# A change to a kernel

A Trainium2 kernel in Tile. Each change is traced through the code before it is run; then its result is given, and at the end why.

## The inputs

From the reference program:

~~~python
D_MODEL = 1024
BATCH = 1
SEQ = 1024
DEPTH = 4
N_MIXERS = 4
EPS = 1e-6
CONV_WIDTH = 1024
CONV_K = 3
FOX_HEADS = 8
FOX_HEAD_DIM = 128
FOX_WIDTH = FOX_HEADS * FOX_HEAD_DIM
Q_BLOCK = 128
GDN_HEADS = 8
GDN_HEAD_DIM = 128
GDN_WIDTH = GDN_HEADS * GDN_HEAD_DIM
GDN_CONV_K = 4
GDN_CHUNK = 64
SWA_HEADS = 16
SWA_KV_HEADS = 4
SWA_GROUP = SWA_HEADS // SWA_KV_HEADS
SWA_HEAD_DIM = 64
SWA_WIDTH = SWA_HEADS * SWA_HEAD_DIM
SWA_KV_WIDTH = SWA_KV_HEADS * SWA_HEAD_DIM
WINDOW = 128
ROPE_THETA = 10000.0
N_CONV_LAYERS = (DEPTH + 3) // 4
N_FOX_LAYERS = (DEPTH + 2) // 4
N_GDN_LAYERS = (DEPTH + 1) // 4
N_SWA_LAYERS = DEPTH // 4
kernel_name = "hybrid_interleaved_mixers"
_drawn_inputs = setup_inputs
def setup_inputs(seed: int = 0) -> dict:
    key = jax.random.key(seed)
    ks = jax.random.split(key, 24)
    f32 = jnp.float32
    D = D_MODEL
    def lin(k, shape):
        return jax.random.normal(k, shape, f32) * (shape[-2] ** -0.5)
    x = jax.random.normal(ks[0], (BATCH, SEQ, D), f32)
    offset = jax.random.randint(ks[1], (BATCH, 1), 0, 1024, dtype=jnp.int32)
    positions = offset + jnp.arange(SEQ, dtype=jnp.int32)[None, :]
    norm_w = 1.0 + 0.1 * jax.random.normal(ks[2], (DEPTH, D), f32)
    final_norm_w = 1.0 + 0.1 * jax.random.normal(ks[3], (D,), f32)
    conv_w_in = lin(ks[4], (N_CONV_LAYERS, D, 4 * CONV_WIDTH))
    conv_w_conv = jax.random.normal(ks[5], (N_CONV_LAYERS, CONV_K, CONV_WIDTH), f32) * (CONV_K ** -0.5)
    conv_w_out = lin(ks[6], (N_CONV_LAYERS, CONV_WIDTH, D))
    fox_w_in = lin(ks[7], (N_FOX_LAYERS, D, 4 * FOX_WIDTH + FOX_HEADS))
    fox_b_f = jax.random.uniform(ks[8], (N_FOX_LAYERS, FOX_HEADS), f32, 1.0, 5.0)
    fox_w_out = lin(ks[9], (N_FOX_LAYERS, FOX_WIDTH, D))
    gdn_w_in = lin(ks[10], (N_GDN_LAYERS, D, 4 * GDN_WIDTH + 2 * GDN_HEADS))
    gdn_w_conv = jax.random.normal(ks[11], (N_GDN_LAYERS, GDN_CONV_K, 3 * GDN_WIDTH), f32) * (GDN_CONV_K ** -0.5)
    gdn_a_log = jnp.log(jax.random.uniform(ks[12], (N_GDN_LAYERS, GDN_HEADS), f32, 1.0, 16.0))
    dt = jnp.exp(jax.random.uniform(ks[13], (N_GDN_LAYERS, GDN_HEADS), f32, math.log(1e-3), math.log(1e-1)))
    gdn_dt_bias = dt + jnp.log(-jnp.expm1(-dt))
    gdn_norm_w = 1.0 + 0.1 * jax.random.normal(ks[14], (N_GDN_LAYERS, GDN_HEAD_DIM), f32)
    gdn_w_out = lin(ks[15], (N_GDN_LAYERS, GDN_WIDTH, D))
    swa_w_in = lin(ks[16], (N_SWA_LAYERS, D, 2 * SWA_WIDTH + 2 * SWA_KV_WIDTH))
    swa_sinks = 0.5 * jax.random.normal(ks[17], (N_SWA_LAYERS, SWA_HEADS), f32)
    swa_w_out = lin(ks[18], (N_SWA_LAYERS, SWA_WIDTH, D))
    return {"x": x, "positions": positions, "norm_w": norm_w, "final_norm_w": final_norm_w,
            "conv_w_in": conv_w_in, "conv_w_conv": conv_w_conv, "conv_w_out": conv_w_out,
            "fox_w_in": fox_w_in, "fox_b_f": fox_b_f, "fox_w_out": fox_w_out,
            "gdn_w_in": gdn_w_in, "gdn_w_conv": gdn_w_conv, "gdn_a_log": gdn_a_log, "gdn_dt_bias": gdn_dt_bias,
            "gdn_norm_w": gdn_norm_w, "gdn_w_out": gdn_w_out,
            "swa_w_in": swa_w_in, "swa_sinks": swa_sinks, "swa_w_out": swa_w_out}
def setup_inputs(seed=0):
    import zlib
    import numpy as np
    out = dict(_drawn_inputs(seed))
    spreads = {}
    factors = {'swa_sinks': 22.402}
    for name, (base, spread) in spreads.items():
        noise = np.random.default_rng([zlib.crc32(name.encode()), seed]).standard_normal(out[name].shape)
        drawn = base * np.exp(spread * noise) if base else spread * noise
        out[name] = __import__('jax').numpy.asarray(drawn.astype(out[name].dtype))
    for name, factor in factors.items():
        out[name] = (out[name] * factor).astype(out[name].dtype)
    return out
~~~

## The kernel

This version passes the check below. Parts that the changes do not touch are left out, as marked.

~~~python
import itertools
import math
from contextlib import ExitStack
import numpy as np
import concourse.bass as bass
import concourse.tile as tile
from concourse import bass_utils, mybir
from concourse.masks import make_identity
from concourse._compat import with_exitstack
F32 = mybir.dt.float32
F32R = mybir.dt.float32r
I32 = mybir.dt.int32
# ... lines 13 to 17 left out
P = 128
D = 1024
S = 1024
NC_ = D // P
NH = 2
HT = S // NH
# ... lines 24 to 26 left out
NB = 3
# ... lines 28 to 36 left out
class Core:
    def __init__(self, ctx, tc, a):
# ... lines 39 to 46 left out
        self.small = ec(tc.tile_pool(name="small", bufs=2))
        self.ps = ec(tc.tile_pool(name="ps", bufs=1, space=PSUM))
        self.dram = ec(tc.tile_pool(name="dram", bufs=1, space=DRAM))
# ... lines 50 to 93 left out
    def psum(self, tag, bufs=None):
# ... lines 95 to 130 left out
    def mixtures(self, p, layer):
# ... lines 132 to 138 left out
        def keep(m, t, hi, lo):
            nc.scalar.copy(hi, t)
            nc.vector.tensor_tensor(lo, t, hi.bitcast(F32), op=ALU.subtract)
            self.mix[m].append((hi, lo))
# ... lines 143 to 145 left out
        for i in range(4):
            t = first_half(i, self.tmp("xr" if i % 2 else "hf", 2))
            nc.vector.tensor_tensor(t, self.last[i], t, op=ALU.subtract)
            m0.append(t)
# ... lines 150 to 160 left out
        for i in range(4):
            m2.append(self.tmp("xr" if i % 2 else "hf", 2))
# ... lines 163 to 227 left out
    def tmp(self, name, bufs=1):
# ... lines 229 to 249 left out
    def rms_rows(self, rs):
        nc = self.nc
        dg = self.tmp("hf", 2).rearrange("p (b k) -> p b k", k=P)
        nc.vector.tensor_tensor(
            dg, self.ident[:, :].unsqueeze(1).broadcast_to([P, 4, P]),
            rs[:, 0:4].unsqueeze(2).broadcast_to([P, 4, P]), op=ALU.mult)
# ... lines 256 to 268 left out
    def start(self, layer, wsrc, st):
        nc = self.nc
        x = self.a["x"]
        E = mybir.EngineType
        scratch = itertools.cycle(("t", "e", "e", "e"))
        bufs = {"t": 2, "e": EB}
        xb, raws = [], []
        for b in range(8):
            xb.append(st.tile([P, D], F32, name="xb", bufs=8))
# ... lines 278 to 283 left out
            for i in {3: (0, 1, 2), 7: (3,)}.get(b, ()) if wsrc else ():
                raws.append(self.raw_wk(wsrc[i // 2][i % 2 * 512:(i % 2 + 1) * 512, :], P))
# ... lines 286 to 306 left out
        with self.tc.manual_schedule(engines={E.PE, E.Activation, E.DVE}):
            for half in range(NH):
                ssqs.append(self.small.tile([P, 4, 2], F32, name="ssq"))
# ... lines 310 to 326 left out
            self.pre.append([self.split_w(raw, P) for raw in raws[2:3]])
            for half in range(NH):
                lows = []
                for c in range(NC_ + 1):
                    if c < NC_:
# ... lines 332 to 342 left out
                        lows.append((c, hf))
                    if c:
                        e, hf = lows.pop(0)
# ... lines 346 to 352 left out
                    if half == 0 and c == 7:
                        rb = self.rms_rows(rs)
                        self.rb.append(rb)
# ... lines 356 to 361 left out
    def out_half(self, half, wload, nxt):
# ... lines 363 to 367 left out
        for fo in range(0 if half else 3):
            w = wload(fo)
            early.append((w, (yield from self.proj_steps(w, half, cs=range(NC_ - 1)))))
        if early:
            yield 0
        for fo in range(NC_):
            xr = self.tmp("xr", 2)
            nc.sync.dma_start(out=xr, in_=self.xd[fo][half])
            if early:
                w, ps = early.pop(0)
# ... lines 378 to 406 left out
    def out_last(self, wload):
# ... lines 408 to 411 left out
        for qr in range(2):
# ... lines 413 to 416 left out
            for i, fo in enumerate(order):
# ... lines 418 to 423 left out
                if ends:
                    ends.pop(0)()
# ... lines 426 to 437 left out
            ends.append(lambda acc=acc, rs=rs: rs.append(self.stats(acc, 2)))
            ends.append(lambda bs=bs, rs=rs: self.rows_late(ots, 1, bs, 0, rs[0]))
# ... lines 440 to 472 left out
def layer_conv(k, out):
# ... lines 474 to 476 left out
    with k.tc.tile_pool(name="cv", bufs=2) as p:
# ... lines 478 to 505 left out
        for f in range(2):
            w = {}
            for n, off in (("c", 1), ("v", 2), ("b", 0), ("z", 3)):
                c0 = off * 1024 + f * P
                w[n] = k.pre.pop(0) if k.pre else k.load_w(w_in[:, c0:c0 + P])
            u, ts = new_u(), []
            for h in range(2):
# ... lines 513 to 516 left out
                ts.append(t)
# ... lines 518 to 529 left out
        with k.tc.manual_schedule(engines={mybir.EngineType.PE}):
# ... lines 531 to 534 left out
            for n, (f, q) in enumerate(quads):
# ... lines 536 to 542 left out
                def operands():
                    if ready:
                        yield ready.pop(0)
# ... lines 546 to 588 left out
def layer_fox(k, out):
# ... lines 590 to 593 left out
    with k.tc.tile_pool(name="fx", bufs=1) as p:
# ... lines 595 to 608 left out
        def wvalues(hd):
            w = []
            c0 = 2048 + hd * P
            for j in range(4):
# ... lines 613 to 626 left out
                w.append((hi, lo))
# ... lines 628 to 657 left out
        def gates():
            nc.vector.tensor_tensor(fl, fl, bf.unsqueeze(1).broadcast_to([P, 8, 8]), op=ALU.add)
# ... lines 660 to 675 left out
        for hd in range(8):
            if hd == 0:
                ks, qs = ks0, qs0
                wv = wvalues(0)
                ks.append(finish(keys(wk_, 1)))
                qs.append(finish(queries(wq, 1)))
# ... lines 682 to 688 left out
            nc.sync.dma_start(out=c_b, in_=cd[hd:hd + 1, :].broadcast_to([P, S]))
            c_m = p.tile([P, 8, P], F32, name="c_m", bufs=1)
            nc.gpsimd.tensor_tensor(c_m, c_b.rearrange("p (b k) -> p b k", k=P),
                                    k.cmask.unsqueeze(1).broadcast_to([P, 8, P]), op=ALU.add)
# ... lines 693 to 701 left out
            for j in range(4):
                pq = []
                for i in (2 * j, 2 * j + 1):
                    pq.append(fox_probs(k, p, i, qs, ks, c_b, c_m))
                ov = k.psum("ov")
                qw = 2 * P
                for kk in range(j + 1):
# ... lines 709 to 712 left out
                    for kb in (2 * kk, 2 * kk + 1):
# ... lines 714 to 720 left out
                        offs.append((kb, off, at - off))
# ... lines 722 to 736 left out
def fox_probs(k, p, i, qs, ks, c_b, c_m):
# ... lines 738 to 747 left out
    for k0 in range(0, n, HT):
# ... lines 749 to 766 left out
        out.append((lg, w))
# ... lines 768 to 806 left out
def layer_swa(k, out):
    nc = k.nc
    w_in = k.a["swa_w_in"][0]
    with k.tc.tile_pool(name="sw", bufs=1) as p:
# ... lines 811 to 854 left out
        def split_keys(m, h):
            a = ka.pop(h)
# ... lines 857 to 866 left out
        def queries(w, g, h):
# ... lines 868 to 870 left out
            for u in range(2):
                q = p.tile([P, HT], F32R, name="qst", bufs=4)
                src = slice(u * 64, u * 64 + 64)
                hs = slice(odd * 64, odd * 64 + 64)
                ls = slice(64 - odd * 64, 128 - odd * 64)
                nc.scalar.copy(q[hs, :], a[src, :])
                if u == odd:
                    hsrc = q[hs, :]
# ... lines 879 to 883 left out
                pair.append(q)
# ... lines 885 to 916 left out
        for j in range(4):
# ... lines 918 to 923 left out
            wv.append((hi, lo))
# ... lines 925 to 929 left out
        with k.tc.manual_schedule(engines={mybir.EngineType.PE}):
            blks = {}
            def stage(n):
                if n in blks and next(blks[n], None) == "end":
                    del blks[n]
# ... lines 935 to 946 left out
            for n in range(64 + 4):
# ... lines 948 to 954 left out
                for s in range(3):
                    stage(n - (0, 2, 3)[s])
# ... lines 957 to 960 left out
                    if s == 2:
                        stage(n - 4)
# ... lines 963 to 975 left out
def swa_block(k, p, g, i, q, kk, vv, sk, band):
# ... lines 977 to 985 left out
    for kb in kbs:
        if runs and runs[-1][0] == kb // 4:
            runs[-1][2] += P
        else:
            runs.append([kb // 4, (kb % 4) * P, P])
# ... lines 991 to 999 left out
        hd = 2 * g + u
# ... lines 1001 to 1006 left out
    nc.gpsimd.tensor_tensor(lg[:, :, :n], lg[:, :, :n], st[:, 2, :].unsqueeze(2).broadcast_to([P, 2, n]), op=ALU.mult)
# ... lines 1008 to 1031 left out
class Gdn:
    def __init__(self, k, p):
# ... lines 1034 to 1037 left out
        self.kT_d, self.kd_d, self.E_d = dt("gkT"), dt("gkd"), dt("gE")
# ... lines 1039 to 1043 left out
    def gate_setup(self):
# ... lines 1045 to 1055 left out
        self.g_d, self.eg_d = (k.dram.tile([8, S], F32, name=n) for n in ("g_d", "eg_d"))
# ... lines 1057 to 1060 left out
    def gates(self):
# ... lines 1062 to 1064 left out
        for h in range(NH):
            ps = yield from k.proj_steps(self.wg, h, 16)
            lg.append(p.tile([P, HT], F32, name="cv", bufs=2)[0:16])
# ... lines 1068 to 1074 left out
        x, e, wt, q, eg = (tmp[:, i] for i in range(5))
        par = lambda i: pc[:, i, :].unsqueeze(2).broadcast_to([P, 8, 8])
# ... lines 1077 to 1098 left out
        nc.scalar.activation(flat(eg), ps[:, 0:64], AF.Exp)
# ... lines 1100 to 1102 left out
        nc.vector.scalar_tensor_tensor(cols[:, 2], beta, -1.0, eg, op0=ALU.mult, op1=ALU.mult)
        yield None
        for i, src in enumerate((G, eg)):
            nc.tensor.transpose(ps[0:64, 128 + i * P:128 + (i + 1) * P], flat(src), k.ident)
        for i, dst in enumerate((self.g_d, self.eg_d)):
# ... lines 1108 to 1113 left out
    def colb(self, q, hd, h):
        return self.col(q, hd, h).unsqueeze(2).broadcast_to([P, 4, P])
    def conv(self, w, grp, h, name, bufs):
        return finish(self.conv_steps(w, grp, h, name, bufs))
    def conv_steps(self, w, grp, h, name, bufs, cut=False):
# ... lines 1119 to 1154 left out
    def decay(self, hd, h):
        p, nc = self.p, self.nc
        b4 = lambda t: t.rearrange("p (c d) -> p c d", d=P)
        hs = slice(h * HT, (h + 1) * HT)
        E = p.tile([P, HT], F32, name="TT", bufs=NB)
        nc.sync.dma_start(out=E, in_=self.g_d[hd:hd + 1, hs].broadcast_to([P, HT]))
        yield
        nc.gpsimd.affine_select(out=b4(E), in_=b4(E), pattern=[[0, 4], [1, P]], compare_op=ALU.is_ge,
                                fill=-1e30, base=0, channel_multiplier=-1)
        yield
        for c in range(4):
            cs = slice(c * P, (c + 1) * P)
            nc.scalar.activation(E[:, cs], E[:, cs], AF.Exp, bias=self.col(1, hd, h)[:, c:c + 1])
        self.E[hd, h] = E
        yield
    def keys(self, hd, h, w):
        k, p, nc = self.k, self.p, self.nc
        b4 = lambda t: t.rearrange("p (c d) -> p c d", d=P)
        kr = yield from self.conv_steps(w, 8 + hd, h, "kT", NB, cut=True)
        yield
        nc.sync.dma_start(out=self.kT_d[hd][h], in_=kr)
        yield
        pt = self.to_tokens(kr)
        rk = self.sumsq(pt, "rk")
        nc.vector.tensor_scalar(rk, rk, EPS, None, op0=ALU.add)
        nc.gpsimd.tensor_tensor(rk, rk, k.mhalf[:, 0:4], op=ALU.pow)
        kq = p.tile([P, 4, 4], F32, name="kq", bufs=3)
        nc.vector.tensor_tensor(kq, self.cols[:, :, hd, h * 4:(h + 1) * 4],
                                rk.unsqueeze(1).broadcast_to([P, 4, 4]), op=ALU.mult)
        yield
        kd = p.tile([P, 4, P], F32, name="vb", bufs=2)
        for c in range(4):
            nc.scalar.mul(kd[:, c, :], pt[:, c, :], kq[:, 3, c:c + 1])
        nc.sync.dma_start(out=self.kd_d[hd][h], in_=kd)
        nc.gpsimd.tensor_copy(self.kg[:, hd * 2 + h, :], kq[:, 2, :])
        E = self.E.pop((hd, h))
        nc.gpsimd.tensor_tensor(b4(E), b4(E), rk.unsqueeze(2).broadcast_to([P, 4, P]), op=ALU.mult)
        nc.sync.dma_start(out=self.E_d[hd][h], in_=E)
        yield
        pb = k.psum("ov")
        nc.tensor.transpose(pb[0:4, 0:P], kq[:, 0, :], k.ident)
        row = p.tile([P, P], F32, name="sn", bufs=3)[0:4]
        nc.scalar.copy(row, pb[0:4, 0:P])
        nc.sync.dma_start(out=self.br_d[hd][h].rearrange("o (c t) -> (o c) t", t=P), in_=row)
        yield
        br = p.tile([P, HT], F32, name="qT", bufs=2)
        nc.sync.dma_start(out=br, in_=self.br_d[hd][h].broadcast_to([P, HT]))
        yield
        nc.gpsimd.tensor_tensor(br, br, E, op=ALU.mult)
        yield
        pa = k.psum("sc", 2)
        for c in range(4):
            cs = slice(c * P, (c + 1) * P)
            nc.tensor.matmul(pa[:, cs], kr[:, cs], kr[:, cs], start=True, stop=True)
        LT = p.tile([P, HT], F32, name="LT", bufs=3)
        nc.vector.tensor_tensor(LT, pa, br, op=ALU.mult)
        nc.sync.dma_start(out=self.chunks(self.LT_d[hd][h]), in_=LT.rearrange("p (c i) -> p c i", i=P))
        yield
        self.blocks(hd, h)
        yield
    def chunks(self, t):
        return bass.AP(tensor=t.tensor, offset=t.offset, ap=[[P, P], [P * 129, 4], [1, P]])
    def blocks(self, hd, h):
        if hd % 4 == 0 and h == 0:
            self.U = self.p.tile([P, 32, 32], F32, name="sU", bufs=2)
        at = (hd % 4) * 32 + h * 16
        src = self.LT_d[hd][h]
        diag = bass.AP(tensor=src.tensor, offset=src.offset, ap=[[32 * 129, 16], [P, 32], [1, 32]])
        self.nc.sync.dma_start(out=self.U[at:at + 16], in_=diag)
    def solve(self, b, U):
        p, nc = self.p, self.nc
        T = p.tile([P, 32, 32], F32, name="sT")
        nc.vector.memset(T, 0.0)
        nc.vector.memset(T.rearrange("p a b -> p (a b)")[:, 0:1024:33], 1.0)
        pr = p.tile([P, HT], F32, name="sp")
        for i in range(1, 32):
            step = HT // i
            for n0 in range(0, i, step):
                n1 = min(i, n0 + step)
                n = n1 - n0
                m = i - n0
                v = pr[:, :n * m].rearrange("p (n j) -> p n j", j=m)
                nc.vector.tensor_tensor(v, T[:, n0:i, n0:n1].rearrange("p j n -> p n j"),
                                        U[:, n0:i, i].unsqueeze(1).broadcast_to([P, n, m]), op=ALU.mult)
                yield
                nc.vector.tensor_reduce(T[:, i, n0:n1], v, axis=AX.X, op=ALU.add, negate=True)
            yield
        nc.sync.dma_start(out=self.T_d[b][0], in_=T)
        nc.vector.tensor_copy(U, T.rearrange("p i n -> p n i"))
        nc.sync.dma_start(out=self.T_d[b][1], in_=U)
        yield
    def advance(self, b, n):
        if b not in self.sol:
            self.sol[b] = self.solve(b, self.U)
        for _ in range(n):
            if next(self.sol[b], 0) == 0:
                break
    def loads(self, hd, h):
        k, p, nc = self.k, self.p, self.nc
        LT = p.tile([P, HT], F32, name="LT", bufs=3)
        nc.sync.dma_start(out=LT.rearrange("p (c i) -> p c i", i=P), in_=self.chunks(self.LT_d[hd][h]))
        TT = p.tile([P, 4, P], F32, name="TT", bufs=NB)
        nc.gpsimd.memset(TT, 0.0)
        T1 = p.tile([P, 4, 64], F32, name="T1", bufs=1)
        nc.gpsimd.memset(T1, 0.0)
        base = (hd % 4) * 32 + h * 16
        for q in range(4):
            qs = slice(32 * q, 32 * q + 32)
            src = [self.T_d[hd // 4][t][base:base + 16, :].rearrange("(c q) (r n) -> q r c n", q=4, n=32)[q] for t in range(2)]
            nc.sync.dma_start(out=TT[qs, :, qs], in_=src[1])
            if q < 3:
                nc.sync.dma_start(out=T1[qs, :, 32:64] if q == 1 else T1[qs, :, 0:32], in_=src[0])
        kT = p.tile([P, HT], F32, name="kT", bufs=NB)
        nc.sync.dma_start(out=kT, in_=self.kT_d[hd][h])
        return LT, TT, T1, kT
    def merge(self, LT, TT, T1):
        k, p, nc = self.k, self.p, self.nc
        LT = LT.rearrange("p (c i) -> p c i", i=P)
        ps = k.psum("pj")
        v32 = lambda a, rows: ps[rows, a:a + 128].rearrange("p (c n) -> p c n", n=32)
        fst = [slice(64 * q, 64 * q + 32) for q in range(2)]
        snd = [slice(64 * q + 32, 64 * q + 64) for q in range(2)]
        Q = p.tile([P, 4, 32], F32, name="Q", bufs=1)
        for q in range(2):
            for c in range(4):
                nc.tensor.matmul(v32(0, snd[q])[:, c, :], LT[fst[q], c, snd[q]], T1[fst[q], c, 0:32], start=True, stop=True)
        for q in range(2):
            nc.vector.tensor_scalar(Q[snd[q]], v32(0, snd[q]), -1.0, None, op0=ALU.mult)
        yield 16
        for c in range(4):
            nc.tensor.matmul(v32(128, snd[0])[:, c, :], TT[snd[0], c, snd[0]], Q[snd[0], c, :], start=True, stop=True)
        for q in range(2):
            for c in range(4):
                nc.tensor.matmul(v32(128, fst[q])[:, c, :], Q[snd[q], c, :], TT[snd[q], c, snd[q]], start=True, stop=True)
        nc.scalar.copy(T1[snd[0], :, 0:32], v32(128, snd[0]))
        for q in range(2):
            nc.scalar.copy(TT[fst[q], :, snd[q]], v32(128, fst[q]))
        yield 40
        lo, up = slice(0, 64), slice(64, 128)
        v64 = lambda rows: ps[rows, 256:512].rearrange("p (c n) -> p c n", n=64)
        for c in range(4):
            nc.tensor.matmul(v64(up)[:, c, :], LT[lo, c, up], T1[lo, c, :], start=True, stop=True)
        Q6 = p.tile([P, 4, 64], F32, name="Q6", bufs=1)
        nc.vector.tensor_scalar(Q6[up], v64(up), -1.0, None, op0=ALU.mult)
        yield 18
        for c in range(4):
            nc.tensor.matmul(v64(lo)[:, c, :], Q6[up, c, :], TT[up, c, up], start=True, stop=True)
        nc.scalar.copy(TT[lo, :, up], v64(lo))
        yield 44
    def wload(self, j, hd):
        if hd < 8:
            self.w[j] = self.k.load_w(self.w_in[:, j * 1024 + hd * P:j * 1024 + (hd + 1) * P])
    def prepare(self, hd, h):
# ... lines 1308 to 1317 stand in the diff
            while True:
                try:
                    yield next(steps)
                except StopIteration as e:
                    return e.value
                n += 1
                if n == vals:
                    yield from self.values()
# ... lines 1326 to 1331 stand in the diff
        if not first:
# ... lines 1333 to 1338 stand in the diff
        if nxt < 16:
            self.ahead.append(self.loads(nxt // 2, nxt % 2))
        sq = self.sumsq(self.to_tokens(q), "sq")
        nc.vector.tensor_scalar(sq, sq, EPS * 128.0, EPS * EPS * 128.0, op0=ALU.mult, op1=ALU.add)
        yield 43
        pq = k.psum("tr")
        for c in range(4):
            cs = slice(c * P, (c + 1) * P)
            nc.tensor.matmul(pq[:, cs], kT[:, cs], q[:, cs], start=True, stop=True)
            if c % 2:
                yield 43
        QK = p.tile([P, HT], F32, name="QK", bufs=2)
        nc.vector.tensor_tensor(QK, pq, E, op=ALU.mult)
        nc.gpsimd.tensor_tensor(q, q, eg, op=ALU.mult)
        self.vals.append((v, hd, h))
        self.prep[hd, h] = [kT, TT, q, sq, QK]
    def values(self):
        for v, hd, h in self.vals:
            vb = self.p.tile([P, 4, P], F32, name="vb", bufs=2)
            self.nc.vector.tensor_tensor(vb, self.to_tokens(v), self.colb(0, hd, h), op=ALU.mult)
            self.prep[hd, h].append(vb)
            yield 43
        self.vals = []
    def kd_load(self, n):
        if n < 64:
            kd = self.p.tile([P, P], F32, name="kd", bufs=3)
            self.nc.sync.dma_start(out=kd, in_=self.kd_d[n // 8][n // 4 % 2][:, (n % 4) * P:(n % 4 + 1) * P])
            self.kds.append(kd)
    def scan(self, hd, h):
        k, p, nc = self.k, self.p, self.nc
        kT, TT, qd, sq, QK, vb = self.prep.pop((hd, h))
        st = self.st if h else None
        so = p.tile([P, 4], F32, name="so", bufs=2)
        late = []
        for c in range(4):
            cs = slice(c * P, (c + 1) * P)
            n = h * 4 + c
            self.kd_load(hd * 8 + n + 2)
            kd = self.kds.pop(0)
            ps = k.psum("sc", 2)
            if st is None:
                r = vb[:, c, :]
            else:
                nc.tensor.matmul(ps[:, 0:P], kT[:, cs], st, start=True, stop=True)
                r = p.tile([P, P], F32, name="r", bufs=2)
                nc.vector.scalar_tensor_tensor(r, ps[:, 0:P], self.kg[:, hd * 2 + h, c:c + 1], vb[:, c, :],
                                               op0=ALU.mult, op1=ALU.add)
            yield MORE[0]
            nc.tensor.matmul(ps[:, P:2 * P], TT[:, c, :], r, start=True, stop=True)
            vn = p.tile([P, P], F32, name="vn", bufs=3)
            ins = nc.vector.tensor_copy(vn, ps[:, P:2 * P])
            with k.tc.issue_after(ins.ins):
                self.advance(1, 1)
            yield MORE[1]
            sn = None
            if n < 7:
                nc.tensor.matmul(ps[:, 2 * P:3 * P], kd, vn, start=True, stop=True)
                sn = p.tile([P, P], F32, name="sn", bufs=3)
                if st is None:
                    ins = nc.vector.tensor_copy(sn, ps[:, 2 * P:3 * P])
                else:
                    ins = nc.vector.scalar_tensor_tensor(sn, st, self.egl[:, hd, n:n + 1],
                                                         ps[:, 2 * P:3 * P], op0=ALU.mult, op1=ALU.add)
                with k.tc.issue_after(ins.ins):
                    self.advance(1, 1)
            late.append((c, st, vn))
            if c == 0:
                if self.tail:
                    yield from self.tail()
                ov = k.psum("ov")
            else:
                for e, s0, v0 in late:
                    es = slice(e * P, (e + 1) * P)
                    if s0 is not None:
                        nc.tensor.matmul(ov[:, es], qd[:, es], s0, start=True, stop=False)
                    nc.tensor.matmul(ov[:, es], QK[:, es], v0, start=(s0 is None), stop=True)
                for e, _, _ in late:
                    es = slice(e * P, (e + 1) * P)
                    jk = p.tile([P, P], F32, name="jk", bufs=1)
                    k.mark = nc.scalar.activation(jk, ov[:, es], AF.Square, accum_out=so[:, e:e + 1])
                late = []
            st = sn
            yield MORE[2]
        self.st = st
        nc.vector.scalar_tensor_tensor(so, so, 1.0 / 128.0, sq, op0=ALU.mult, op1=ALU.add)
        nc.gpsimd.tensor_tensor(so, so, k.mhalf[:, 0:4], op=ALU.pow)
        os_ = p.tile([P, 4, P], F32, name="os", bufs=1)
        nc.vector.tensor_tensor(os_, ov.rearrange("p (c d) -> p c d", d=P), so.unsqueeze(2).broadcast_to([P, 4, P]),
                                op=ALU.mult)
        def tail():
            pt = self.to_tokens(os_.rearrange("p c d -> p (c d)"))
            y = k.Y[hd][h]
            nc.vector.scalar_tensor_tensor(y, pt.rearrange("p c d -> p (c d)"), self.won, y, op0=ALU.mult, op1=ALU.mult)
            if hd == 7:
                k.split_y(7, h)
            yield
        self.tail = tail
FILL = 1300
HOPS = 13
ZF, ZL = 3, 8
ROWS = {10: (4, 4, 4), 11: (4, 4, 4), 12: (4, 4, 4), 13: (4, 3, 3), 14: (4, 3, 3), 15: (3, 3, 3), 16: (99,)}
LAG = 5
MORE = (25, 0, -25)
def layer_gdn(k, out):
    with k.tc.tile_pool(name="gd", bufs=1) as p:
        g = Gdn(k, p)
        g.E = {}
        g.prep, g.kds, g.ahead, g.w, g.vals, g.tail, g.sol = {}, [], [], {}, [], None, {}
        run = lambda it: [None for _ in it]
        zs = {}
        none = iter(())
        def zraw(c, j):
            raw = p.tile([P, 4, P], F32, name="LT", bufs=3) if j else p.tile([P, 4, P], F32, name="os")
            k.nc.sync.dma_start(out=raw, in_=g.w_in[j * 512:(j + 1) * 512, 3 * 1024 + c * P:3 * 1024 + (c + 1) * P]
                                .rearrange("(c p) n -> p c n", p=P))
            return raw
        def zsplit(c, raw):
            hi = p.tile([P, 4, P], F32R, name="cv", bufs=2)
            lo = p.tile([P, 4, P], F32R, name="QK", bufs=2)
            k.nc.scalar.copy(hi, raw)
            k.nc.gpsimd.tensor_tensor(lo, raw, hi.bitcast(F32), op=ALU.subtract)
            zs.setdefault(c, []).append((hi, lo))
        raws = []
        def gate(c, h):
            load = h and c < 7
            if load:
                raws.append(zraw(c + 1, 1))
            for i, u in enumerate(k.gate2_steps(zs[c], c, h)):
                if i == 0 and not h and 0 < c < 7:
                    raws.append(zraw(c + 1, 0))
                if load and i % 4 == 3:
                    zsplit(c + 1, raws.pop(0))
                yield u
        for c in range(2):
            zs[c] = k.load_w(g.w_in[:, 3 * 1024 + c * P:3 * 1024 + (c + 1) * P])
        yield from gate(0, 0)
        half = gate(1, 0)
        for _ in range(BEFORE_STATS + BEFORE_NORM + AFTER_NORM - 8):
            yield next(half)
        g.gate_setup()
        E_ = mybir.EngineType
        def take(it, n=1):
            for _ in range(n):
                next(it, None)
        stages = {}
        def stage(n, count=1):
            take(stages.get(n, none), count)
        with k.tc.manual_schedule(engines={E_.PE}):
            other = k.gate2_steps(zs[0], 0, 1)
            for _ in range(8):
                take(half, 1)
                take(other, 1)
            take(half, 1)
            take(other, 1)
            gts = g.gates()
            take(gts, 17)
            zfill = itertools.chain(gate(1, 1), *(gate(c, h) for c in range(2, 8) for h in range(NH)))
            g.wload(1, 0)
            fill = itertools.chain(*(g.prepare(i // 2, i % 2) for i in range(16)),
                                   itertools.islice(out, 6), g.values(), out)
            stages[0] = g.keys(0, 0, g.w[1])
            stage(0, 5)
            take(gts)
            stage(0, 4)
            take(zfill, 10)
            take(gts)
            take(zfill, 3)
            take(gts)
            stage(0)
            late = g.decay(0, 0)
# ... lines 1509 to 1539 stand in the diff
                solve()
                take(zfill if n < 17 else fill, ZF if n < 10 else ZL - ZL // 2 if n < 17 else 5)
# ... lines 1542 to 1558 stand in the diff
                    step(n)
            step(16)
            g.ahead.append(g.loads(0, 0))
# ... lines 1562 to 1568 stand in the diff
            for i in range(16):
                while len(g.prep.get((i // 2, i % 2), ())) < 6:
                    next(fill)
                for j, extra in enumerate(g.scan(i // 2, i % 2)):
                    if i == 14 and j < 7:
                        k.split_y(j, 0)
                    quota = FILL // HOPS + (extra or 0)
                    while done < quota:
                        c = next(fill)
                        done += c
                        if c == 0:
                            assert i == 15 and j > 3
                    done -= quota
            for _ in range(3):
                next(out)
            run(g.tail())
            with k.tc.issue_after(k.mark.ins):
                for c in range(7):
                    k.split_y(c, 1)
    yield
W_OUT = {0: "conv_w_out", 1: "fox_w_out", 2: "gdn_w_out", 3: "swa_w_out"}
LAYERS = {0: layer_conv, 1: layer_fox, 2: layer_gdn, 3: layer_swa}
@with_exitstack
def hybrid(ctx, tc, layers, *aps):
    a = dict(zip(_INS + ["rope_cols", "out"], aps))
    k = Core(ctx, tc, a)
    if layers[0] != 0:
        with tc.tile_pool(name="st", bufs=1) as p:
            k.start(layers[0], None, p)
            for c in range(NC_):
                k.residual(c)
    if 3 in layers and 0 not in layers:
        with tc.tile_pool(name="rt", bufs=1) as p:
            rope_tables(k, p)
    outs, body = [], []
    for i, l in enumerate(layers):
        last = i == len(layers) - 1
        wload = lambda fo, keep=None, eng=None, l=l: k.load_w(a[W_OUT[l]][0, :, fo * P:(fo + 1) * P], eng=eng, keep=keep)
        nxt = None if last else layers[i + 1]
        outs.append([k.out_half(0, wload, nxt), k.out_last(wload) if last else k.out_half(1, wload, nxt)])
        body.append(LAYERS[l](k, outs[i][0]))
    for i, (first, second) in enumerate(outs):
        finish(body[i])
        if i == len(layers) - 1:
            k.fin = ctx.enter_context(tc.tile_pool(name="fin", bufs=1))
            body.append(iter(()))
        with tc.manual_schedule(engines={mybir.EngineType.PE}):
            for steps, other in ((first, second), (second, body[i + 1])):
                for c in steps:
                    for _ in range(-c):
                        next(other, None)
_INS = ["x", "positions", "norm_w", "final_norm_w", "conv_w_in", "conv_w_conv", "conv_w_out",
        "fox_w_in", "fox_b_f", "fox_w_out", "gdn_w_in", "gdn_w_conv", "gdn_a_log", "gdn_dt_bias",
        "gdn_norm_w", "gdn_w_out", "swa_w_in", "swa_sinks", "swa_w_out"]
_OUTS = [((1, S, D), "float32")]
ALL = (0, 1, 2, 3)
def rope_cols():
    half = 32
    f = 10000.0 ** (-np.arange(half) / half)
    sg = np.concatenate([-2.0 * np.ones(half), 2.0 * np.ones(half)])
    return np.ascontiguousarray(np.stack([np.tile(f, 4), np.tile(sg, 2)], 1).astype(np.float32))
def kernel(**inputs):
    import concourse.bacc as _bacc
    from concourse.bass_utils import run_bass_kernel_spmd as _run
    nc = _bacc.Bacc("TRN2", target_bir_lowering=False, num_devices=1)
    arrays, args = {}, []
    for name in _INS:
        arr = np.ascontiguousarray(inputs[name])
        arrays[f"in_{name}_dram"] = arr
        args.append(nc.dram_tensor(f"in_{name}_dram", arr.shape, mybir.dt.from_np(arr.dtype), kind="ExternalInput").ap())
    cols = rope_cols()
    arrays["rope_cols_dram"] = cols
    args.append(nc.dram_tensor("rope_cols_dram", cols.shape, F32, kind="ExternalInput").ap())
    for i, (shape, dtype) in enumerate(_OUTS):
        args.append(nc.dram_tensor(f"out_{i}_dram", shape, mybir.dt.from_np(np.dtype(dtype)), kind="ExternalOutput").ap())
    with tile.TileContext(nc, schedule_with_timeline_sim=True) as tc:
        hybrid(tc, ALL, *args)
    r = _run(nc, [arrays], core_ids=[0])
    return r.results[0]["out_0_dram"]
~~~

## The check

Each version is built for the chip and then run in the instruction-level simulator with its race detector on. The run must end, and the outputs must be finite and agree with the reference within bounds. A version can fail by a data race, a semaphore race, a deadlock, NaN or inf, wrong values, a read of memory that it has not written, or a refusal by the build. The simulator fills memory that was never written with NaN and refuses most reads of bytes that still belong to an earlier tile. Tile gives a tile its slot at its first write; tiles of one tag take their slots in the order in which the code first writes them, while other ready work may be reordered; a deadlock over slots is found when the kernel is built.

## Change 1, to the kernel above

~~~diff
--- before.py
+++ after.py
@@ -1308,10 +1308,12 @@
         k, p, nc = self.k, self.p, self.nc
         hs = slice(h * HT, (h + 1) * HT)
         LT, TT, T1, kT = self.ahead.pop(0)
-        E = p.tile([P, HT], F32, name="LT", bufs=3)
-        nc.sync.dma_start(out=E, in_=self.E_d[hd][h])
-        eg = p.tile([P, HT], F32, name="LT", bufs=3)
-        nc.sync.dma_start(out=eg, in_=self.eg_d[hd:hd + 1, hs].broadcast_to([P, HT]))
+        def decays():
+            E = p.tile([P, HT], F32, name="LT", bufs=3)
+            nc.sync.dma_start(out=E, in_=self.E_d[hd][h])
+            eg = p.tile([P, HT], F32, name="LT", bufs=3)
+            nc.sync.dma_start(out=eg, in_=self.eg_d[hd:hd + 1, hs].broadcast_to([P, HT]))
+            return E, eg
         mg = self.merge(LT, TT, T1)
         def mixed(steps, vals, every):
             n = 0
@@ -1326,6 +1328,8 @@
                 if every and n % every == 0:
                     yield from itertools.islice(mg, 1)
         first = hd == 0
+        if not first:
+            E, eg = decays()
         q = yield from mixed(self.conv_steps(self.w[0], hd, h, "qT", 2), LAG, 0 if first else 2)
         if h:
             self.wload(0, hd + 1)
@@ -1333,6 +1337,8 @@
             yield from mg
         v = yield from mixed(self.conv_steps(self.w[2], 16 + hd, h, "cv", 2), 0, 2)
         yield from mg
+        if first:
+            E, eg = decays()
         if h:
             self.wload(2, hd + 1)
         nxt = hd * 2 + h + 1
@@ -1509,31 +1515,31 @@
             take(late)
             def step(n):
                 hd, h = n // 2, n % 2
-                dec = decs.pop(0)
+                dec = g.decay(hd, h) if n < 16 else none
                 if n < 16:
                     cur = stages[n] = g.keys(hd, h, g.w[1])
                 else:
                     cur = zfill if n == 16 else fill
                 rows = list(ROWS.get(n, ()))
                 solve = lambda: rows and g.advance(0, rows.pop(0))
-                stage(n - 3)
                 if n < 15 and h:
                     wraw = kraw.pop(0)
                     g.w[1] = [k.split_w(r, P) for r in wraw]
-                if n > 1:
-                    take(dec)
                 take(cur, 2)
+                stage(n - 3)
+                take(dec)
+                take(cur, 3)
+                stage(n - 3)
                 stage(n - 2)
-                take(cur, 3)
-                stage(n - 2)
-                stage(n - 3)
                 solve()
                 if n in ROWS:
                     take(zfill, ZL // 2)
                 take(cur, 4 if n < 16 else 3)
+                stage(n - 3)
+                stage(n - 2)
                 if n == 1:
                     take(late, 2)
-                    take(dec)
+                take(dec)
                 stage(n - 1, 2)
                 if n < 14 and not h:
                     kraw.append([k.raw_wk(g.w_in[j * 512:(j + 1) * 512, 1024 + (hd + 1) * P:1024 + (hd + 2) * P], P) for j in range(2)])
@@ -1542,17 +1548,12 @@
                 take(dec)
                 if n < 16:
                     take(cur)
-                stage(n - 2)
                 stage(n - 1)
-                decs.append(g.decay((n + 1) // 2, (n + 1) % 2) if n < 15 else none)
-                take(decs[0])
                 solve()
                 if n == 14:
                     g.wload(0, 0)
                 if n == 15:
                     g.wload(2, 0)
-            decs = [g.decay(0, 1)]
-            take(decs[0])
             kraw = [[k.raw_wk(g.w_in[j * 512:(j + 1) * 512, 1024 + P:1024 + 2 * P], P) for j in range(2)]]
             with k.tc.manual_schedule(engines={E_.Activation, E_.Pool}):
                 for n in range(1, 16):
@@ -1562,7 +1563,7 @@
             for j in range(2):
                 g.kd_load(j)
             step(17)
-            stage(15, 2)
+            stage(15, 3)
             take(zfill, 30)
             g.advance(1, 24)
             done = 0
~~~

### Trace

1. The diff in order.
 - `prepare`: the loads of `E` and `eg` (tag "LT", bufs 3) move into `decays()`. It is called before the first conv when `hd > 0`, and after `yield from mg` when `hd == 0`.
 - `step`, start: `dec` is now `g.decay(hd, h)` made inside step n (tag "TT", bufs 3). Previously it was made at the end of step n-1.
 - `step`, middle: the `stage(n - 3)`, `stage(n - 2)` and `take(dec)` calls move. `n-3` now has three calls and `n-2` two; before it was two and three.
 - `step`, end: the late `stage(n - 2)` and the `decs` list go, and so does the pre-loop `decs`.
 - After `step(17)`: `stage(15, 2)` becomes `stage(15, 3)`.

2. How many resumptions does each `keys` generator get?
 - New: step n gives 2+3+4+1 = 10. Step n+1 gives `stage(n - 1, 2)` and `stage(n - 1)`, reaching 13. Step n+2 gives 2, reaching 15. Step n+3 gives 3, reaching 18.
 - Old: 10, 13, then 3 gives 16, then 2 gives 18.
 - Key block 0 gets 5+4+1 = 10 before the loop and then follows the same table.
 - Block 15 in the new code: 10, 13 at step 16, 15 at step 17, then `stage(15, 3)` makes 18. The totals agree.

3. What does each resumption do? After `conv_steps` returns, `keys` has nine yields of its own. The body of `conv_steps` is left out, so its yield count K is not printed. Both versions give exactly 18, and the last call was raised from 2 to 3 to keep that number. This fits K = 9, with `self.blocks(hd, h)` run by the 18th resumption. A larger K would leave block 15 without its `blocks` in the passing code. With K = 8 the 17th would do it, and the third call in `stage(15, 3)` would be spare. The numbering below takes K = 9:
 - 11 stores `kT_d`
 - 12 makes `kq`
 - 13 pops `self.E`
 - 14 transposes `kq`
 - 15 loads `br`
 - 16 multiplies `br` by E
 - 17 makes LT
 - 18 runs `blocks`

4. Is `self.E[hd, h]` set before the pop? `decay` needs three resumptions, and step n contains three `take(dec)`, the last before `take(cur)`. The pop is the 13th resumption, in step n+1. For block 0, `take(late)` and `take(late, 2)` both precede the final `stage(0)` of step 1. The key is always present.

5. Does "TT" with three slots hold? E(n) is first written at the first `take(dec)` of step n, just after `stage(n - 3)`, which is the 16th resumption of block n-3: `nc.gpsimd.tensor_tensor(br, br, E, op=ALU.mult)`, the last read of E(n-3). Only n-2, n-1 and n are then live. At n = 3, E(3) takes the slot of E(0) after that read. After step 16, E(14) and E(15) are live, and `g.loads(0, 0)` takes the third slot, since E(13) was finished at the start of that step. No slot cycle appears.

6. "kT", three slots: the final tensor comes from the conv, whose write line is left out. The 17th resumption of n-3, which reads `kr` last, now follows `take(cur, 5)` in total but precedes `take(cur, 4)`. A write after the projection's eight contraction blocks would come later than that. "qT", two slots: `br` of block n-3 is last read at resumption 17, the second `stage(n - 3)`, ahead of the `br` load of block n-2 in that step. "kq", three slots: it lives from resumption 12 to 14, so at most two overlap.

7. `solve` consumes what `blocks` writes. `blocks` loads 16 partitions at a time: `at = (hd % 4) * 32 + h * 16`, into `self.U[at:at + 16]`. Batch 0 needs blocks n = 0 to 7; n = 7 (hd 3, h 1) fills 96+16 = 112 to 127. `ROWS` begins at 10 with `(4, 4, 4)`, so the first `solve()` of step 10 runs `g.advance(0, 4)`, creating `self.solve(0, self.U)`. Is block 7's load emitted by then?
 - Old step 10: `stage(n - 3)` at the start is resumption 17 of block 7. A second `stage(n - 3)` stands directly before `solve()` and is resumption 18, which runs `blocks(3, 1)`. The tile was full.
 - New step 10: block 7 enters at 15 (10 in step 7, 13 after step 8, 15 after step 9). The first `stage(7)` is 16. The second is 17, making LT and storing it to `LT_d`. Then come `stage(8)` and `solve()`. The third `stage(7)`, resumption 18, stands after `take(cur, 4 ...)`, below `solve()`.

8. What do those four rows read? The first resumption of `solve` sets T by memset and then issues, for i = 1, `nc.vector.tensor_tensor(v, ..., U[:, n0:i, i].unsqueeze(1).broadcast_to([P, n, m]), op=ALU.mult)`. That is U[:, 0:1, 1] over all 128 partitions. Partitions 0 to 111 were loaded by blocks 0 to 6, block 6 in step 9. Partitions 112 to 127 of this "sU" tile have no writer emitted yet. Could Tile order the read after the later DMA? It tracks dependencies in the order of the code, so the later DMA into U becomes a write after a read and must wait for the multiply. Reordering of ready work cannot reverse it.

9. Is there another writer of those partitions? `self.U` is created at `hd % 4 == 0 and h == 0` with no memset, and the only writes are the `diag` loads and the final `nc.vector.tensor_copy(U, ...)` at the end of `solve`. None comes earlier. The bytes are unwritten or belong to a tile of an earlier pool. The next resumptions read more columns of the same 16 partitions in the same state.

10. Batch 1: `stage(15, 3)` brings block 15 to 18 before `g.advance(1, 24)`, so its U is complete. U is rebound at `blocks(4, 0)` in step 11, after the batch 0 generator has captured its tile. Only batch 0 is early.

11. `prepare`: for `hd == 0` the names `E` and `eg` are bound before `nc.vector.tensor_tensor(QK, pq, E, op=ALU.mult)`. For `hd > 0` they are bound before the conv. `LT`, `E` and `eg` fit three slots, and in the first head they are requested after `merge` has finished with LT. The next `loads` follows them in either case. This part closes.

12. Weighing: slots and E's order hold. The decisive place is the first `solve()` of step 10, which reads partitions 112 to 127 of U one resumption ahead of `blocks(3, 1)`. It is certain on every schedule if the 18th resumption runs `blocks`, as the matched totals indicate; the remaining doubt is the hidden yield count of `conv_steps`. The forecast is a refused read of unwritten or stale bytes, met before any NaN reaches an output.

Verdict before the run: it reads memory that it has not written, or goes out of bounds (chance of passing: 10 in 100).

### Result

The version read memory that it had not written, or went out of bounds.

~~~text
RuntimeError: Attempt to read data for sbuf tensor sU_10283 (id: 1648) accessed memory that's potentially conflicting with
  - vhi_7860 (line 639, id: 1270)
~~~

## Trying a fix

Steps 7 to 9 found this fault. `sU_10283` (id 1648) is the batch 0 tile; partitions 112 to 127 lack their load at step 10's first `solve()`. Those bytes still belong to `vhi_7860` (line 639, id 1270). The repair must place `solve()` after the third `stage(n - 3)`.

~~~diff
--- before.py
+++ after.py
@@ -1532,9 +1532,9 @@
                 stage(n - 3)
                 stage(n - 2)
-                solve()
                 if n in ROWS:
                     take(zfill, ZL // 2)
                 take(cur, 4 if n < 16 else 3)
                 stage(n - 3)
+                solve()
                 stage(n - 2)
                 if n == 1:
~~~

At step 10 the third `stage(n - 3)` now emits `blocks(3, 1)` before the generator's first read, so all 128 partitions have a writer. The count of `solve()` calls per step and the change's staging stay as they are; batch 0 still ends within step 16, ahead of `g.loads(0, 0)`. The build already accepted the slots. The remaining risk is a later fault that the refused read hid, such as one in the moved `decays()`. Chance of passing: 88 in 100.

The patched version passed the check.

The pass bears out that `solve()` may follow the third `stage(n - 3)`; the patched version was not run on a chip. It cures the fault. It gives up the first `solve()` ahead of `take(cur, 4 if n < 16 else 3)` in steps 11 to 16 too, where batch 0's loads were already emitted. "Must place `solve()`" is too strong: it is enough that `blocks(3, 1)` is emitted before the generator's first read, whether the first rows come later or the stage call comes earlier. The count of 18 rests on the left-out `conv_steps`.

## Why change 1 failed

The deciding rule is the code's emission order: a load emitted after a read cannot feed it, and Tile makes that load wait for the read. Before the change, block 7 entered step 10 one resumption further on, and the `stage(n - 3)` directly before `solve()` emitted its load. A chip (not run) would compute rows 1 and 2 of T for block 7 from stale bytes, so it is harmed too.

The trace in hindsight. The forecast was right. Step 7 decided it; steps 8 and 9 carried the count to the unloaded partitions.

Step 8 is wrong in "those four rows": `advance(0, 4)` is four resumptions, a multiply and a reduce for each of i = 1 and i = 2, so two rows.

Step 3 inferred K = 9 from left-out `conv_steps`. The result supports it, since with K = 8 the 17th resumption would have run `blocks` before `solve()`. Step 6's "kT" remark rests on a guess about when the conv first writes its tile. Step 9 left open unwritten or stale bytes; the message shows an earlier tile's. The patched version's pass agrees with the closures of steps 4, 5, 10 and 11.

To carry over. When calls that advance a producer generator are moved around within a loop step, recount its resumptions up to each consumer call rather than only the total, and check that every partial write of a shared tile whose bytes a read needs is emitted before that read.
